# A change to a kernel

A Trainium2 kernel in Tile. Each change is traced through the code before it is run; then its result is given, and at the end why.

## The inputs

From the reference program:

~~~python
D_MODEL = 2048
BATCH = 1
SEQ = 256
DEPTH = 1
ATTN_HEADS = 8
HEAD_DIM = 128
ATTN_WIDTH = ATTN_HEADS * HEAD_DIM
REC_WIDTH = D_MODEL - ATTN_WIDTH
MIX_WIDTH = ATTN_WIDTH + REC_WIDTH
REC_BLOCKS = 8
REC_BLOCK = REC_WIDTH // REC_BLOCKS
CONV_WIDTH = 4
LRU_C = 8.0
IN_COLS = 3 * ATTN_WIDTH + 2 * REC_WIDTH
DILATED_PATTERNS = ((128, 1), (512, 4), (2048, 16))
ROPE_THETA = 10000.0
NEG_INF = -1e30
PEER_HEADS = 8
PEER_NKEYS = 128
PEER_EXPERTS = PEER_NKEYS * PEER_NKEYS
PEER_QDIM = 256
PEER_HALF = PEER_QDIM // 2
PEER_TOPK = 16
PEER_CHUNK = 128
DN_ALPHA = (2.0 * DEPTH) ** 0.25
DN_BETA = (8.0 * DEPTH) ** -0.25
LN_EPS = 1e-5
kernel_name = 'hymba_rglru_dilated_attn_peer'
_first_inputs = setup_inputs
_narrow_inputs = setup_inputs
~~~

The reference program's inputs, by name, type and shape:

~~~text
x: float32 [1, 256, 2048]
positions: int32 [1, 256]
w_in: float32 [1, 2048, 5120]
conv_w: float32 [1, 4, 1024]
conv_b: float32 [1, 1024]
rg_w_a: float32 [1, 8, 128, 128]
rg_b_a: float32 [1, 1024]
rg_w_x: float32 [1, 8, 128, 128]
rg_b_x: float32 [1, 1024]
lru_lambda: float32 [1, 1024]
gn_attn: float32 [1, 1024]
gn_rec: float32 [1, 1024]
w_out: float32 [1, 2048, 2048]
ln1_g: float32 [1, 2048]
ln1_b: float32 [1, 2048]
peer_wq: float32 [1, 2048, 2048]
peer_keys1: float32 [1, 128, 128]
peer_keys2: float32 [1, 128, 128]
peer_u: float32 [1, 16384, 2048]
peer_v: float32 [1, 16384, 2048]
ln2_g: float32 [1, 2048]
ln2_b: float32 [1, 2048]
~~~

## The kernel

This version passes the check below. Parts that the changes do not touch are left out, as marked.

~~~python
import math
from contextlib import ExitStack
import numpy as np
import concourse.bass as bass
import concourse.tile as tile
from concourse import mybir
from concourse._compat import with_exitstack
F32 = mybir.dt.float32
F32R = mybir.dt.float32r
F16 = mybir.dt.float16
I32 = mybir.dt.int32
U32 = mybir.dt.uint32
AF = mybir.ActivationFunctionType
ALU = mybir.AluOpType
AX = mybir.AxisListType
PSUM = bass.MemoryType.PSUM
P = 128
D = 2048
ND = D // P
T = 256
NT = T // P
H = 8
HD = 128
KTOP = 16
NK = 128
ALPHA = 2.0 ** 0.25
EPS = 1e-5
EPS_SCALED = EPS / math.sqrt(2.0)
MASK = -1e30
LOWEST = -3.0e38
CAND = [(a, b) for a in range(KTOP) for b in range(KTOP) if (a + 1) * (b + 1) <= KTOP]
NCAND = len(CAND)
CSEG = []
for _a in range(5):
    CSEG.append((sum((KTOP // (i + 1)) for i in range(_a)), _a, 1, KTOP // (_a + 1)))
CSEG.append((CSEG[-1][0] + CSEG[-1][3], 5, 3, 2))
CSEG.append((CSEG[-1][0] + 6, 8, 8, 1))
V_CONVW, V_CONVB, V_BA, V_BX, V_LAM, V_GNA, V_GNR, V_G1, V_B1 = 0, 32, 40, 48, 56, 64, 72, 80, 96
NVEC = 112
TWO_PI = 2.0 * math.pi
TURN_SCALE = float(np.nextafter(np.float32(TWO_PI), np.float32(0)))
PIECE_LOG = (20, 9, -2)
RND = 1.5 * 2.0 ** 23
GATE_SCALE = 2.0 ** 15
D0 = 48
LISTS = {"A": (0, D0, 28, 9, 38), "B": (D0, NK, 45, 16, 62)}
WQ_EVERY, WQ_TICK = 4, 2.0
U_EVERY, U_TICK, C_TICK, MIX_SPAN, M_EVERY, F_EVERY = 1000, 3.6, 2.6, 1.0, 1, 2
L_EVERY, L_TICK, M_TICK = 1000, 0.7, 1.0
PRE, HOTS, ROWS = 0, 4, 5
RAWS, HIS, LOS = 4, 4, 3
SEND_RATE, SEND_RATE_1 = 0.8, 0.25
def _turn_parts(scale):
    f = (scale / TWO_PI) % 1.0
    if f > 0.5:
        f -= 1.0
    hi = round(f * 2.0 ** 12) / 2.0 ** 12
    mid = round((f - hi) * 2.0 ** 24) / 2.0 ** 24
    lo = f - hi - mid
    return hi, mid, lo
@with_exitstack
def hybrid_layer_kernel(ctx: ExitStack, tc: tile.TileContext, t):
    nc = tc.nc
    dve, act, pool, pe = nc.vector, nc.scalar, nc.gpsimd, nc.tensor
    const = ctx.enter_context(tc.tile_pool(name="const", bufs=1))
    big = ctx.enter_context(tc.tile_pool(name="big", bufs=1))
    stream = ctx.enter_context(tc.tile_pool(name="stream", bufs=3))
    psum = ctx.enter_context(tc.tile_pool(name="psum", bufs=8, space=PSUM))
    dram = ctx.enter_context(tc.tile_pool(name="dram", bufs=1, space=bass.MemoryType.DRAM))
    def bank(name):
        return psum.tile([P, 512], F32, tag="ps", name=name)
    sides = []
    def side(gen, rate=None):
        sides.append([gen, 0.0, rate])
    def tick(n=1.0):
        for s in list(sides):
            s[1] += n if s[2] is None else s[2]
            while s[1] > 0:
                c = next(s[0], None)
                if c is None:
                    sides.remove(s)
                    break
                s[1] -= c
    def flush():
        while sides:
            tick()
    def load(src):
        raw = stream.tile([P, 1024], F32, tag="raw", name="raw", bufs=RAWS)
        nc.sync.dma_start(raw, src)
        return raw
    def weights(src, eng=None):
        return split(load(src), eng)
    def split(raw, eng=None):
        hi = stream.tile([P, 1024], F32R, tag="hi", name="hi", bufs=HIS)
        lo = stream.tile([P, 1024], F32R, tag="lo", name="lo", bufs=LOS)
        act.copy(hi, raw)
        (eng or dve).tensor_sub(lo, raw, hi.bitcast(F32))
        return hi, lo
    def mm3(out, ah, al, bh, bl, start, stop):
        pe.matmul(out, ah, bh, start=start, stop=False)
        pe.matmul(out, al, bh, start=False, stop=False)
        pe.matmul(out, ah, bl, start=False, stop=stop)
    xhl = big.tile([P, ND, 2, T], F32R, tag="act", name="xhl")
    def load_x(u):
        raw = load(t["xT"][u])
        hi = xhl[:, 4 * u:4 * u + 4, 0, :]
        r3 = raw.rearrange("p (d t) -> p d t", d=4)
        act.copy(hi, r3)
        dve.tensor_sub(xhl[:, 4 * u:4 * u + 4, 1, :], r3, hi.bitcast(F32))
    front = ExitStack()
    misc = front.enter_context(tc.tile_pool(name="misc", bufs=1))
    small = front.enter_context(tc.tile_pool(name="small", bufs=2))
    fr = front.enter_context(tc.tile_pool(name="front", bufs=1))
    def f8(shape, name, dt=F32):
        return fr.tile(shape, dt, tag="f8", name=name, bufs=11)
    ident = const.tile([P, P], F32, name="ident")
    identr = const.tile([P, P], F32R, name="identr")
    vec = const.tile([P, NVEC], F32, name="vec")
    keysT = const.tile([P, 2, NK], F32, name="keysT")
    iota = const.tile([P, NK], F32, name="iota")
    pidx = const.tile([P, 1], F32, name="pidx")
    mult_c = misc.tile([P, 384], F32, name="mult_c")
    bias_c = misc.tile([P, 384], F32, name="bias_c")
    pos_i = misc.tile([P, NT], I32, name="pos_i")
    freq = misc.tile([P, 64], F32, name="freq")
    rope = misc.tile([P, 2, NT, 2, 2, 64], F32, name="rope")
    def setup():
        pool.memset(ident, 1.0)
        pool.affine_select(ident, ident, pattern=[[-1, P]], compare_op=ALU.is_equal, fill=0.0, base=0,
                           channel_multiplier=1)
        pool.tensor_copy(identr, ident)
        pool.iota(iota, pattern=[[1, NK]], base=0, channel_multiplier=0, allow_small_or_imprecise_dtypes=True)
        pool.iota(pidx, pattern=[[0, 1]], base=0, channel_multiplier=1, allow_small_or_imprecise_dtypes=True)
        nc.sync.dma_start(pos_i, t["positions"])
        nc.sync.dma_start(freq, t["freq"].partition_broadcast(P))
# ... lines 136 to 140 left out
        pos_f = misc.tile([P, NT], F32, name="pos_f")
        dve.tensor_copy(pos_f, pos_i)
        RW = [P, NT, 64]
        ang, acc, piece, tr, rd, fine = (misc.tile(RW, F32, name=n) for n in
# ... lines 145 to 147 left out
        def wrap(x):
            dve.tensor_scalar(rd, x, RND, RND, op0=ALU.add, op1=ALU.subtract)
            dve.tensor_sub(x, x, rd)
        for j, lg in enumerate(PIECE_LOG):
            hi, mid, lo = _turn_parts(2.0 ** lg)
            m = RND * 2.0 ** lg
            inv = 2.0 ** -lg
            dve.tensor_scalar(piece, ang, m, m, op0=ALU.add, op1=ALU.subtract)
            dve.tensor_sub(ang, ang, piece)
            dst = acc if j == 0 else tr
            dve.tensor_scalar(dst, piece, hi * inv, None, op0=ALU.mult)
            wrap(dst)
# ... lines 160 to 177 left out
    def rsqrt(dst, src, scale, eps, post, pl, tag):
        w = list(src.shape)
        y = pl.tile(w, F32, tag=tag + "y", name="rs_y", bufs=1)
        q = pl.tile(w, F32, tag=tag + "q", name="rs_q", bufs=1)
        dve.tensor_scalar(y, src, scale, eps, op0=ALU.mult, op1=ALU.add)
        act.activation(q, y, AF.Sqrt, bias=0.0, scale=1.0)
        dve.reciprocal(dst, q)
        dve.tensor_tensor(q, dst, dst, op=ALU.mult)
        dve.tensor_tensor(q, q, y, op=ALU.mult)
        dve.tensor_scalar(q, q, -0.5 * post, 1.5 * post, op0=ALU.mult, op1=ALU.add)
        dve.tensor_tensor(dst, dst, q, op=ALU.mult)
# ... lines 189 to 192 left out
        ps = [bank(f"{name}{i}") for i in range(NT)]
# ... lines 194 to 205 left out
    def rotate(ps, which, half):
        dst = f8([P, 4, T], f"{'qk'[which]}T{half}")
        qkT[which, half] = dst
        rot = []
        for i in range(NT):
            src = ps[i].rearrange("p (h d) -> p h d", h=4)
            A = small.tile([P, 4, HD], F32, tag="ropeA", name="ropeA")
            B = small.tile([P, 4, HD], F32, tag="ropeB", name="ropeB", bufs=1)
# ... lines 214 to 228 left out
    PART = ((0, 128), (128, 384))
    def attend(half, ps):
# ... lines 231 to 236 left out
        for pair in range(2):
# ... lines 238 to 245 left out
            for h in hs:
                sc = scs[h]
                s = small.tile([P, 384], F32, tag="s", name="s")
                mx = small.tile([P, NT], F32, tag="mx", name="mx")
                p = small.tile([P, 384], F32, tag="p", name="p")
                den = small.tile([P, NT], F32, tag="den", name="den")
# ... lines 252 to 254 left out
                nmx = small.tile([P, NT], F32, tag="nmx", name="nmx")
# ... lines 256 to 268 left out
            for h in hs:
# ... lines 270 to 272 left out
                pT[h] = small.tile([P, 384], F32, tag="pT", name="pT")
# ... lines 274 to 287 left out
    def attn_mix():
        ssq = misc.tile([P, NT], F32, name="ssq")
        ra = misc.tile([P, NT], F32, name="ra")
# ... lines 291 to 301 left out
        for i in range(NT):
            for q in range(2):
# ... lines 304 to 306 left out
                raw = small.tile([P, 4, P], F32, tag="ropeA", name="mraw")
# ... lines 308 to 313 left out
    sp2 = const.tile([P, 8], F32, name="sp2")
    sp4 = const.tile([P, 8], F32, name="sp4")
    hb = const.tile([P, 16], F32, name="hb")
    ones = const.tile([P, P], F32, name="ones")
    def decay():
        lam = vec[:, V_LAM:V_LAM + 8]
        e1, e2, e3 = (misc.tile([P, 8], F32, name=n) for n in ("e1", "e2", "e3"))
# ... lines 321 to 323 left out
        act.activation(e1, e1, AF.Tanh, bias=0.0, scale=1.0 / 32.0)
# ... lines 325 to 344 left out
    def pair(ps, wh, wl, sl, m, dt):
        if dt:
            pe.matmul(ps[:, 0:T], wl[:, sl], m[:, dt, 0, :], start=False, stop=False)
        pe.matmul(ps, wh[:, sl], m[:, dt].rearrange("p a t -> p (a t)"), start=dt == 0, stop=dt == ND - 1)
        if not dt:
            pe.matmul(ps[:, 0:T], wl[:, sl], m[:, dt, 0, :], start=False, stop=False)
    def fold(dst, ps, pl):
        tmp = pl.tile([P, T], F32, tag="fold", name="fold")
        act.copy(tmp, ps[:, T:2 * T])
        dve.tensor_tensor(dst, ps[:, 0:T], tmp, op=ALU.add)
    wg = f8([P, 2, 8, P], "wg")
    rg = {}
    def inputs_of(n, ps):
        xr = small.tile([P, T], F32, tag="xr", name="xr")
# ... lines 359 to 367 left out
        gp = bank("gp")
# ... lines 369 to 378 left out
        nt = small.tile([P, T], F32, tag="xr", name="nt")
# ... lines 380 to 393 left out
    def gate_of(n, ps):
        ge, rec, sqp = rg["ge"], rg["rec"], rg["sqp"]
        fold(ge[:, n, :], ps, small)
        act.activation(ge[:, n, :], ge[:, n, :], AF.Gelu_apprx_tanh, bias=0.0, scale=1.0)
        yield 1
        dve.tensor_tensor(rec[:, n, :], rec[:, n, :], ge[:, n, :], op=ALU.mult)
        act.activation(sqp[:, n, :], rec[:, n, :], AF.Square, bias=0.0, scale=1.0)
        yield 1
        if n == 7:
            yield from rec_mix()
    mixR = []
    def rec_mix():
# ... lines 406 to 409 left out
        rr = misc.tile([P, T], F32, name="rr")
        rsqrt(rr, ssp[:, 0:T], 1.0 / (H * HD), EPS, 1.0 / ALPHA, small, "rr")
        yield 1
        for n in range(8):
            dve.scalar_tensor_tensor(rec[:, n, :], rec[:, n, :], vec[:, V_GNR + n:V_GNR + n + 1], rr,
                                     op0=ALU.mult, op1=ALU.mult)
            act.copy(mixR[0][:, n, :], rec[:, n, :])
            dve.tensor_sub(mixR[1][:, n, :], rec[:, n, :], mixR[0][:, n, :].bitcast(F32))
            if n % 2:
                yield 1
    side(setup())
    def recur(ns):
        for n in ns:
            ps = bank("rec")
            for q in range(2):
                wh, wl = weights(t["w_rec"][n, q])
                for j in range(8):
                    pair(ps, wh, wl, slice(j * P, (j + 1) * P), xhl, 8 * q + j)
                tick()
            side(inputs_of(n, ps) if n < 8 else gate_of(n - 8, ps))
    for half in range(2):
        for which in range(2):
            ps = project(3 * half + which, "qk"[which])
            side(rotate(ps, which, half))
            if half == 0 and which == 1:
                nc.sync.dma_start(wg, t["w_gate"])
                side(decay())
        ps = project(3 * half + 2, "v")
        if half:
            def both(ps=ps):
                yield from attend(1, ps)
                yield from attn_mix()
            side(both())
        else:
            side(attend(0, ps))
            for k in ("xc", "tA", "tI", "dd", "rec"):
                rg[k] = f8([P, 8, T], k)
        recur(range(4 * half, 4 * half + 4))
    for k in ("ge", "sqp"):
        rg[k] = f8([P, 8, T], k)
# ... lines 450 to 452 left out
    st = misc.tile([P, NT, 4, 6], F32, name="st")
    zp = {}
    def project_out(nch, part):
        if part == 0:
            zp[nch] = [bank(f"z{i}") for i in range(NT)]
        mix = mixA if part == 0 else mixR
        for g in range(4):
            wh, wl = weights(t["w_out"][nch, 4 * part + g])
            for i in range(NT):
                for j in range(2):
                    k = 2 * g + j
                    mm3(zp[nch][i], mix[0][:, k, i * P:(i + 1) * P], mix[1][:, k, i * P:(i + 1) * P],
                        wh[:, j * 512:(j + 1) * 512], wl[:, j * 512:(j + 1) * 512],
                        start=part == 0 and k == 0, stop=part == 1 and k == 7)
            tick()
        if part == 0:
            for i in range(NT):
                for j in range(4):
                    for hl in range(2):
                        pe.matmul(zp[nch][i][:, j * P:(j + 1) * P], xhl[:, 4 * nch + j, hl, i * P:(i + 1) * P],
                                  identr, start=False, stop=False)
    def evac_out(nch):
        for i in range(NT):
            dve.bn_stats(st[:, i, nch, :], zp[nch][i])
            act.copy(z[i][:, nch * 512:(nch + 1) * 512], zp[nch][i])
    project_out(0, 0)
    project_out(1, 0)
# ... lines 480 to 485 left out
    hT = big.tile([P, ND, 2, T], F32R, tag="act", name="hT")
    cf = []
    for i in range(NT):
        mv = small.tile([P, 2], F32, tag=f"mv{i}", name="mv")
        dve.bn_aggr(mv, st[:, i].rearrange("p a b -> p (a b)"))
        rs = small.tile([P, 1], F32, tag=f"rs{i}", name="rs")
        rsqrt(rs, mv[:, 1:2], 1.0, EPS_SCALED, 1.0, small, f"ln{i}")
        cf.append((mv[:, 0:1], rs))
    for q in range(4):
        for i in range(NT):
            sl = slice(q * 512, (q + 1) * 512)
            dve.tensor_scalar(z[i][:, sl], z[i][:, sl], cf[i][0], cf[i][1], op0=ALU.subtract, op1=ALU.mult)
            tp = bank("ztp")
            for j in range(4):
                pe.transpose(tp[:, j * P:(j + 1) * P], z[i][:, (4 * q + j) * P:(4 * q + j + 1) * P], ident)
            raw = small.tile([P, 4, P], F32, tag="ropeA", name="hraw")
            for j in range(4):
                dt = 4 * q + j
                act.activation(raw[:, j, :], tp[:, j * P:(j + 1) * P], AF.Identity,
                               bias=vec[:, V_B1 + dt:V_B1 + dt + 1], scale=vec[:, V_G1 + dt:V_G1 + dt + 1])
            hi = hT[:, 4 * q:4 * q + 4, 0, i * P:(i + 1) * P]
            dve.tensor_copy(hi, raw)
            dve.tensor_sub(hT[:, 4 * q:4 * q + 4, 1, i * P:(i + 1) * P], raw, hi.bitcast(F32))
    front.close()
    rt = ctx.enter_context(tc.tile_pool(name="route", bufs=1))
    gather = ctx.enter_context(tc.tile_pool(name="gather", bufs=ROWS))
    low = ExitStack()
    gpool = low.enter_context(tc.tile_pool(name="gpool", bufs=1))
    Gs = gpool.tile([P, NK, P], F32, name="Gs")
    Gd = dram.tile([NK, P, T], F32, name="Gd")
    scratch = Gs.rearrange("p a b -> p (a b)")
    sco = scratch[:, 0:16 * T].rearrange("p (r t) -> p r t", r=16)
    ex = scratch[:, 16 * T:16 * T + 6 * P].rearrange("p (i c h k) -> p i c h k", i=NT, c=3, h=H)
    slot = rt.tile([P, 2, T], F16, name="slot")
    gate = rt.tile([P, 2, T], F16, name="gate")
    irep = rt.tile([P, NK, 4], F16, name="irep")
    iotab = rt.tile([P, NK], F16, name="iotab")
    upper = rt.tile([P, NK], F32, name="upper")
    pick = rt.tile([P, 4, P], F16, name="pick")
    quarter = rt.tile([P, 1], F32, name="quarter")
    def tables():
        pool.iota(irep, pattern=[[1, NK], [0, 4]], base=0, channel_multiplier=0,
                  allow_small_or_imprecise_dtypes=True)
        pool.tensor_copy(iotab, iota)
        pool.affine_select(upper, ones, pattern=[[1, NK]], compare_op=ALU.is_gt, fill=0.0, base=0,
                           channel_multiplier=-1)
        dve.tensor_scalar(quarter, pidx, 1.0 / 32.0, -15.5 / 32.0, op0=ALU.mult, op1=ALU.add)
        dve.tensor_scalar(quarter, quarter, RND, RND, op0=ALU.add, op1=ALU.subtract)
        m32 = rt.tile([P, 4, 32], F32, tag="qf", name="m32")
        pool.iota(m32, pattern=[[0, 4], [1, 32]], base=0, channel_multiplier=0,
                  allow_small_or_imprecise_dtypes=True)
        for b in range(4):
            dve.tensor_scalar(pick[:, b, :], m32.rearrange("p a b -> p (a b)"), 32.0 * b, pidx, op0=ALU.add,
                              op1=ALU.is_equal)
        yield 1.5
    def top16(vals, idx, s):
        dve.max(vals[:, 0:8], s)
        dve.max_index(idx[:, 0:8], vals[:, 0:8], s)
        dve.match_replace(s, vals[:, 0:8], s, LOWEST)
        dve.max(vals[:, 8:16], s)
        dve.max_index(idx[:, 8:16], vals[:, 8:16], s)
    def scores(gq, ps):
        r0 = 4 * gq
        for j in range(4):
            qf = rt.tile([P, T], F32, tag="qf", name="qf")
            fold(qf, ps[j], rt)
            yield 0.4
            if j % 2 == 0:
                sc = bank("ks")
            for i in range(NT):
                c0 = (2 * (j % 2) + i) * NK
                pe.matmul(sc[:, c0:c0 + NK], qf[:, i * P:(i + 1) * P], keysT[:, j % 2, :], start=True, stop=True)
            if j % 2:
                act.copy(sco[:, r0 + j - 1:r0 + j + 1, :], sc.rearrange("p (j k) -> p j k", j=2))
        ready.add(gq)
    def choose(gq):
        r0 = 4 * gq
        G4 = NT * 2
        vals = rt.tile([P, G4, 2, KTOP], F32, tag="vals", name="vals")
        idx = rt.tile([P, G4, 2, KTOP], U32, tag="idx", name="idx")
        for i in range(NT):
            for j in range(4):
                g4, f = 2 * i + j // 2, j % 2
                top16(vals[:, g4, f], idx[:, g4, f], sco[:, r0 + j, i * P:(i + 1) * P])
                yield 0.65
        idf = rt.tile([P, G4, 2, KTOP], F32, tag="idf", name="idf")
        dve.tensor_copy(idf, idx)
        dve.tensor_scalar(idf[:, :, 0, :], idf[:, :, 0, :], float(NK), None, op0=ALU.mult)
        cs = rt.tile([P, G4, NCAND], F32, tag="cs", name="cs")
        ce = rt.tile([P, G4, NCAND], F32, tag="ce", name="ce")
        for dst, src in ((cs, vals), (ce, idf)):
            for off, a0, na, nb in CSEG:
                dve.tensor_tensor(dst[:, :, off:off + na * nb].rearrange("p h (a b) -> p h a b", a=na),
                                  src[:, :, 0, a0:a0 + na].unsqueeze(3).to_broadcast([P, G4, na, nb]),
                                  src[:, :, 1, 0:nb].unsqueeze(2).to_broadcast([P, G4, na, nb]), op=ALU.add)
            yield 1.0
        top = rt.tile([P, G4, KTOP], F32, tag="top", name="top")
        pos = rt.tile([P, G4, KTOP], U32, tag="idx", name="pos")
        for g4 in range(G4):
            top16(top[:, g4], pos[:, g4], cs[:, g4])
            yield 0.55
        pf = rt.tile([P, G4, KTOP], F32, tag="vals", name="pf")
        dve.tensor_copy(pf, pos)
        gt = rt.tile([P, G4, KTOP], F32, tag="gt", name="gt")
        dve.tensor_tensor(gt, top, top[:, :, 0:1].to_broadcast([P, G4, KTOP]), op=ALU.subtract)
        act.activation(gt, gt, AF.Exp, bias=0.0, scale=1.0)
        eid = rt.tile([P, G4, KTOP], F32, tag="idf", name="eid")
        for g4 in range(G4):
            for s8 in range(0, KTOP, 4):
                shp = [P, 4, NCAND]
                eq = rt.tile(shp, F32, tag="eq", name="eq", bufs=2)
                dve.tensor_tensor(eq, iota[:, 0:NCAND].unsqueeze(1).to_broadcast(shp),
                                  pf[:, g4, s8:s8 + 4].unsqueeze(2).to_broadcast(shp), op=ALU.is_equal)
                dve.tensor_tensor(eq, eq, ce[:, g4, :].unsqueeze(1).to_broadcast(shp), op=ALU.mult)
                yield 0.55
                dve.tensor_reduce(eid[:, g4, s8:s8 + 4], eq, axis=AX.X, op=ALU.add)
                yield 0.28
        den = rt.tile([P, G4], F32, tag="gden", name="gden")
        dve.tensor_reduce(den, gt, axis=AX.X, op=ALU.add)
        dve.tensor_scalar(den, den, ALPHA / GATE_SCALE, None, op0=ALU.mult)
        dve.reciprocal(den, den)
        for i in range(NT):
            hs = slice(2 * gq, 2 * gq + 2)
            g2 = slice(2 * i, 2 * i + 2)
            dve.tensor_tensor(ex[:, i, 2, hs], gt[:, g2], den[:, g2].unsqueeze(2).to_broadcast([P, 2, KTOP]),
                              op=ALU.mult)
            dve.tensor_scalar(ex[:, i, 0, hs], eid[:, g2], 1.0 / NK, -63.5 / NK, op0=ALU.mult, op1=ALU.add)
            dve.tensor_scalar(ex[:, i, 0, hs], ex[:, i, 0, hs], RND, RND, op0=ALU.add, op1=ALU.subtract)
            dve.scalar_tensor_tensor(ex[:, i, 1, hs], ex[:, i, 0, hs], -float(NK), eid[:, g2],
                                     op0=ALU.mult, op1=ALU.add)
        yield 1.5
    def slots():
        for i in range(NT):
            tp = bank("stp")
            for c in range(3):
                pe.transpose(tp[:, c * P:(c + 1) * P], ex[:, i, c].rearrange("p h k -> p (h k)"), ident)
            sl = slice(i * P, (i + 1) * P)
            act.copy(slot[:, :, sl], tp[:, 0:256].rearrange("p (a t) -> p a t", a=2))
            rest = rt.tile([P, P], F32, tag="qf", name="rest")
            act.copy(gate[:, 0, sl], tp[:, 256:384])
            dve.tensor_sub(rest, tp[:, 256:384], gate[:, 0, sl])
            act.copy(gate[:, 1, sl], rest)
        yield 1.5
    G_SHAPE = [P, NK, 4]
    done = set()
    def across(x):
        return x.unsqueeze(1).to_broadcast(G_SHAPE)
    def spread(half, count, gates):
        wait = []
        def finish():
            t0, oa, ob, parts = wait.pop(0)
            if gates:
                gp = bank("gp2")
            for j in range(4):
                if gates:
                    for x in range(2):
                        pe.matmul(gp[:, j * NK:(j + 1) * NK], ob[:, :, j], parts[x][:, :, j], start=x == 0,
                                  stop=x == 1)
                if count:
                    pe.matmul(cnt["ps"][:, half * NK:(half + 1) * NK], ob[:, :, j], oa[:, :, j],
                              start=t0 + j == 0, stop=t0 + j == P - 1)
            if gates:
                act.activation(Gs[:, :, t0:t0 + 4].rearrange("p i t -> p t i"),
                               gp.rearrange("p (t i) -> p t i", t=4), AF.Copy, bias=0.0, scale=1.0 / GATE_SCALE)
        for t0 in range(0, P, 4):
            sl = slice(half * P + t0, half * P + t0 + 4)
            oa = rt.tile(G_SHAPE, F16, tag="ta", name="oa", bufs=HOTS)
            ob = rt.tile(G_SHAPE, F16, tag="tb", name="ob", bufs=HOTS)
            dve.tensor_tensor(oa, irep, across(slot[:, 0, sl]), op=ALU.is_equal)
            dve.tensor_tensor(ob, irep, across(slot[:, 1, sl]), op=ALU.is_equal)
            if len(wait) > HOTS - 2:
                finish()
            yield 0.7
            parts = []
            for x in range(2 if gates else 0):
                pt = rt.tile(G_SHAPE, F16, tag=f"tp{x}", name=f"part{x}", bufs=HOTS)
                dve.tensor_tensor(pt, oa, across(gate[:, x, sl]), op=ALU.mult)
                parts.append(pt)
            wait.append((t0, oa, ob, parts))
            if gates:
                yield 0.7
        while wait:
            finish()
            yield 0.7
    def send(half):
        for c in range(0, NK, 8):
            tc.keep_in_program_order(act.dma_start(
                Gd[c:c + 8, :, half * P:(half + 1) * P].rearrange("i p t -> p i t"), Gs[:, c:c + 8, :]))
            yield 1.0
        done.add(("sent", half))
    lists = {}
    for which, (lo, hi, t0_end, t1_start, tiles) in LISTS.items():
        lists[which] = dict(lo=lo, hi=hi, t0_end=t0_end, t1_start=t1_start, tiles=tiles,
                            idx=const.tile([P, tiles], I32, name=f"lidx{which}"),
                            valid=const.tile([P, tiles], F32, name=f"valid{which}"))
    idx4 = const.tile([P, 4, lists["B"]["tiles"]], I32, name="idx4")
    bad = const.tile([P, 8], F32, name="bad")
    flag = const.tile([P, 1], I32, name="flag")
    def listing(which):
        L = lists[which]
        lo, hi, TL = L["lo"], L["hi"], L["tiles"]
        C = hi - lo
        cls = rt.tile([P, 3, C], F32, tag="cls", name="cls")
        run = rt.tile([P, 3, C], F32, tag="run", name="run")
        pp = rt.tile([P, 2, C], F32, tag="pp", name="pp")
        dve.tensor_scalar(pp, cnt["ps"][:, 0:2 * NK].rearrange("p (a i) -> p a i", a=2)[:, :, lo:hi], 0.0, None,
                          op0=ALU.is_gt)
        dve.tensor_tensor(cls[:, 1], pp[:, 0], pp[:, 1], op=ALU.mult)
# ... lines 694 to 697 left out
        tot = rt.tile([P, 4], F32, tag="tot", name="tot")
        dve.memset(tot, 0.0)
        dve.tensor_copy(tot[:, 0:3], run[:, :, C - 1])
        yield 1.5
        bp = bank("base")
        pe.matmul(bp[:, 0:4], upper, tot, start=True, stop=True)
        pe.matmul(bp[:, 4:8], ones, tot, start=True, stop=True)
        base = rt.tile([P, 8], F32, tag="base", name="base")
        act.copy(base, bp[:, 0:8])
        na, nb, n_c = base[:, 4:5], base[:, 5:6], base[:, 6:7]
        dve.tensor_tensor(nb, na, nb, op=ALU.add)
# ... lines 709 to 722 left out
        atb = rt.tile([P, C], F16, tag="atb", name="atb")
        pkb = rt.tile([P, C], F16, tag="pkb", name="pkb")
# ... lines 725 to 728 left out
        yield 3.5
        lp = bank("list")
        wait = []
        def finish():
            c0, om, ok = wait.pop(0)
            for j in range(4):
                pe.matmul(lp[:, 0:2 * TL], om[:, :, j], ok[:, :, :, j].rearrange("p a k -> p (a k)"),
                          start=c0 + j == 0, stop=c0 + j == C - 1)
        for c0 in range(0, C, 4):
            sl = slice(c0, c0 + 4)
            shp = [P, TL, 4]
            om = rt.tile(G_SHAPE, F16, tag="ta", name="om", bufs=HOTS)
            eq = rt.tile(shp, F16, tag="tb", name="eqk", bufs=HOTS)
            ok = rt.tile([P, 2, TL, 4], F16, tag="tp0", name="ok", bufs=HOTS)
# ... lines 743 to 745 left out
            dve.tensor_scalar(ok[:, 1], eq, pidx, None, op0=ALU.mult)
            wait.append((c0, om, ok))
            if len(wait) > 1:
                finish()
            yield 1.0
        finish()
        yield 1.0
        lf = rt.tile([P, 2, TL], F32, tag="cls", name="lf")
        act.copy(lf, lp[:, 0:2 * TL].rearrange("p (a k) -> p a k", a=2))
        if which == "B":
            lfb = rt.tile([P, 2, TL], F16, tag="atb", name="lfb")
            dve.tensor_copy(lfb, lf)
            ip = bank("idx4")
            for b in range(4):
                pe.matmul(ip[:, 2 * b * TL:2 * (b + 1) * TL], pick[:, b, :], lfb.rearrange("p a k -> p (a k)"),
                          start=True, stop=True)
            q4 = rt.tile([P, 4, 2, TL], F32, tag="run", name="q4")
            act.copy(q4.rearrange("p b a k -> p (b a k)"), ip[:, 0:8 * TL])
            dve.scalar_tensor_tensor(q4[:, :, 0], q4[:, :, 0], float(NK), q4[:, :, 1], op0=ALU.mult, op1=ALU.add)
            dve.tensor_scalar(idx4, q4[:, :, 0], 4.0, quarter, op0=ALU.mult, op1=ALU.add)
        dve.scalar_tensor_tensor(lf[:, 0], lf[:, 0], float(NK), lf[:, 1], op0=ALU.mult, op1=ALU.add)
        dve.tensor_copy(L["idx"], lf[:, 0])
        yield 1.5
        done.add(which)
    def route():
        yield from tables()
        for gq in range(4):
            while gq not in ready:
                yield 2.6
            yield from choose(gq)
        yield from slots()
        cnt["ps"] = bank("count")
        done.add("chosen")
        yield from spread(0, True, True)
        side(send(0), SEND_RATE)
        yield from spread(1, True, False)
        yield from listing("B")
        yield from listing("A")
        while ("sent", 0) not in done:
            yield 2.6
        yield from spread(1, False, True)
        side(send(1), SEND_RATE_1)
        for c in range(1, 6):
            dve.tensor_tensor(bad[:, 0:1], bad[:, 0:1], bad[:, c:c + 1], op=ALU.max)
        dve.tensor_copy(flag, bad[:, 0:1])
        while ("sent", 1) not in done:
            yield 2.6
    cnt = {}
    ready = set()
    unit = 0
    def relief(every):
        nonlocal unit
        unit += 1
        return None if unit % every == 0 else pool
    side(route())
    for gq in range(4):
        ps = [bank(f"q{j}") for j in range(4)]
        for g in range(8):
            wh, wl = weights(t["wq"][gq, g], relief(WQ_EVERY))
            for d in range(2):
                for j in range(4):
                    pair(ps[j], wh, wl, slice(d * 512 + j * P, d * 512 + (j + 1) * P), hT, 2 * g + d)
            tick(WQ_TICK)
        side(scores(gq, ps))
    Ad = {"A": dram.tile([D0, P, T], F32, name="AdA"),
          "B": dram.tile([lists["B"]["tiles"], P, T], F32, name="AdB")}
    halves = [[i for i in range(NT) if (k < lists["B"]["t0_end"], k >= lists["B"]["t1_start"])[i]]
              for k in range(lists["B"]["tiles"])]
    def project_u(ps, wh, wl, q, hv):
        for j in range(8):
            sl = slice(j * P, (j + 1) * P)
            dt = 8 * q + j
            if len(hv) == 2:
                pe.matmul(ps[:, 0:T], wh[:, sl], hT[:, dt, 0, :], start=dt == 0, stop=False)
                pe.matmul(ps[:, 0:T], wh[:, sl], hT[:, dt, 1, :], start=False, stop=False)
                pe.matmul(ps[:, 0:T], wl[:, sl], hT[:, dt, 0, :], start=False, stop=dt == ND - 1)
            else:
                ts = slice(hv[0] * P, (hv[0] + 1) * P)
                if dt:
                    pe.matmul(ps[:, 0:P], wl[:, sl], hT[:, dt, 0, ts], start=False, stop=False)
                pe.matmul(ps[:, 0:T], wh[:, sl], hT[:, dt, :, ts], start=dt == 0, stop=dt == ND - 1)
                if not dt:
                    pe.matmul(ps[:, 0:P], wl[:, sl], hT[:, dt, 0, ts], start=False, stop=False)
    def activate(ps, dst, hv):
        av = rt.tile([P, T], F32, tag="av", name="av", bufs=3)
        if len(hv) == 2:
            act.activation(av, ps[:, 0:T], AF.Gelu_apprx_tanh, bias=0.0, scale=1.0)
            act.dma_start(dst, av)
        else:
            tmp = rt.tile([P, P], F32, tag="half", name="half", bufs=2)
            act.copy(tmp, ps[:, P:T])
            dve.tensor_tensor(tmp, ps[:, 0:P], tmp, op=ALU.add)
            act.activation(av[:, 0:P], tmp, AF.Gelu_apprx_tanh, bias=0.0, scale=1.0)
            act.dma_start(dst[:, hv[0] * P:(hv[0] + 1) * P], av[:, 0:P])
    def dense(k, every):
        ps = bank("u")
        for q in range(2):
            wh, wl = weights(t["u"][k, q], relief(every))
            project_u(ps, wh, wl, q, (0, 1))
            if "B" in done and len(todo) > 4 * len(order) - 4 * AHEAD:
                fetch(1)
            tick(M_TICK if "A" in done else U_TICK if "chosen" in done else C_TICK)
        activate(ps, Ad["A"][k], (0, 1))
    fetched = {}
    todo = []
    def fetch(n=1):
        while n and todo:
            k, b = todo.pop(0)
            if b == 0:
                fetched[k] = gather.tile([P, D], F32, tag="row", name="ug")
            pool.indirect_dma_start(out=fetched[k][:, b * 512:(b + 1) * 512], out_offset=None, in_=t["un"],
                                    in_offset=bass.IndirectOffsetOnAxis(ap=idx4[:, b, k:k + 1], axis=0))
            n -= 1
    def listed(k, n):
        ps = bank("u")
        src = fetched.pop(k).rearrange("p (b x j) -> p x b j", b=4, x=ND)
        for q in range(2):
            raw = stream.tile([P, 1024], F32, tag="raw", name="raw", bufs=RAWS)
            dve.transpose(raw.rearrange("p (x b j) -> p x b j", x=8, b=4), src[:, 8 * q:8 * q + 8])
            wh, wl = split(raw, pool if (2 * n + q) % L_EVERY == L_EVERY - 1 else None)
            project_u(ps, wh, wl, q, halves[k])
            fetch(2)
            tick(L_TICK)
        activate(ps, Ad["B"][k], halves[k])
    def spaced(a, b):
        return [x for _, _, x in sorted([((i + 0.5) / len(a), 0, x) for i, x in enumerate(a)] +
                                        [((i + 0.5) / len(b), 1, x) for i, x in enumerate(b)], key=lambda y: y[:2])]
    def by_class(t0_end, t1_start, tiles, a=1.0, b=1.0):
        keyed = [((k + 0.5) / t1_start * a, k) for k in range(t1_start)]
        keyed += [((k + 0.5) / (t0_end - t1_start) * b, t1_start + k) for k in range(t0_end - t1_start)]
        return keyed + [((k + 0.5) / (tiles - t0_end), t0_end + k) for k in range(tiles - t0_end)]
    b = lists["B"]
    single = [k for k in range(b["tiles"]) if len(halves[k]) == 1]
    whole = [k for k in range(b["tiles"]) if len(halves[k]) == 2]
    order = spaced(single, whole)
    todo += [(k, b) for k in order for b in range(4)]
    AHEAD = ROWS - 1
    k = 0
    while k < PRE or k < D0 and len(todo) > 4 * len(order) - 4 * AHEAD:
        dense(k, (F_EVERY if "B" in done else U_EVERY) if "chosen" in done else 1000)
        k += 1
    while "B" not in done:
        tick(U_TICK)
    fetch(max(0, 4 * AHEAD - (4 * len(order) - len(todo))))
    for n, j in enumerate(spaced(order, [("dense", x) for x in range(k, D0)])):
        if isinstance(j, tuple):
            dense(j[1], M_EVERY)
        else:
            listed(j, n)
    flush()
    low.close()
    vp = ctx.enter_context(tc.tile_pool(name="vp", bufs=1))
    identw = vp.tile([P, 4, P], F32R, name="identw")
# ... lines 899 to 909 left out
    fin = vp.tile([P, 4, D], F32, tag="fin", name="fin", bufs=1)
# ... lines 911 to 916 left out
    def users(which, k):
        L = lists[which]
        return [i for i in range(NT) if (k < L["t0_end"], k >= L["t1_start"])[i]]
# ... lines 920 to 922 left out
    st2 = rt.tile([P, NT, 4, 6], F32, name="st2")
    def settle(i):
        for j in range(4):
            dve.bn_stats(st2[:, i, j, :], yb[i][j])
            act.copy(fin[:, i, j * 512:(j + 1) * 512], yb[i][j])
    def finish(i, stats, y):
        mv = rt.tile([P, 2], F32, tag="mv2", name="mv2", bufs=2)
        dve.bn_aggr(mv, stats[:, i].rearrange("p a b -> p (a b)"))
        rs = rt.tile([P, 1], F32, tag="rs2", name="rs2", bufs=2)
        rsqrt(rs, mv[:, 1:2], 1.0, EPS_SCALED, 1.0, rt, "l2")
        for m in range(4):
            sl = slice(m * 512, (m + 1) * 512)
            dve.scalar_tensor_tensor(y[:, i, sl], y[:, i, sl], mv[:, 0:1], fin[:, 2, sl],
                                     op0=ALU.subtract, op1=ALU.mult)
            dve.scalar_tensor_tensor(y[:, i, sl], y[:, i, sl], rs, fin[:, 3, sl], op0=ALU.mult, op1=ALU.add)
            if m % 2:
                sl = slice((m - 1) * 512, (m + 1) * 512)
                nc.sync.dma_start(t["out"][i * P:(i + 1) * P, sl], y[:, i, sl])
    for n, (which, k) in enumerate(order):
        L = lists[which]
        use = users(which, k)
        cols = slice(use[0] * P, (use[-1] + 1) * P)
        vr = gather.tile([P, D], F32, tag="row", name="vr")
        off = bass.IndirectOffsetOnAxis(ap=L["idx"][:, k:k + 1], axis=0)
        pool.indirect_dma_start(out=vr, out_offset=None, in_=t["v"], in_offset=off)
        gr = vp.tile([P, T], F32, tag="gr", name="gr", bufs=3)
        pool.indirect_dma_start(out=gr, out_offset=None, in_=Grows, in_offset=off)
        ar = vp.tile([P, T], F32, tag="ar", name="ar", bufs=3)
# ... lines 951 to 954 left out
        wr = vp.tile([P, T], F32, tag="wr", name="wr", bufs=2)
        dve.scalar_tensor_tensor(wr[:, cols], gr[:, cols], L["valid"][:, k:k + 1], ar[:, cols], op0=ALU.mult,
                                 op1=ALU.mult)
        wh = vp.tile([P, T], F32R, tag="vwh", name="vwh", bufs=2)
        wl = vp.tile([P, T], F32R, tag="vwl", name="vwl", bufs=2)
# ... lines 960 to 973 left out
    with tc.If(need > 0):
# ... lines 975 to 986 left out
        with tc.For_i(0, NK, 1) as it:
# ... lines 988 to 991 left out
            wr = vp.tile([P, T], F32, tag="wr", name="dwr", bufs=2)
            act.activation(wr, ps[:, 0:T], AF.Gelu_apprx_tanh, bias=0.0, scale=1.0)
            gr = vp.tile([P, T], F32, tag="gr", name="dgr", bufs=3)
            nc.sync.dma_start(gr, Gd[bass.ds(it, 1)].rearrange("a p d -> (a p) d"))
            dve.tensor_tensor(wr, wr, gr, op=ALU.mult)
            vr = gather.tile([P, D], F32, tag="row", name="dvr")
# ... lines 998 to 1021 left out
    def cols512(a):
        n = a.shape[1] // 512
        return a.reshape(8, 2, P, n, 512).transpose(3, 0, 2, 1, 4).reshape(n, 8, P, 1024)
# ... lines 1025 to 1031 left out
    def cv(a):
        return a.reshape(-1, P).T
# ... lines 1034 to 1043 left out
def kernel(**inputs):
# ... lines 1045 to 1048 left out
    aps = {k: nc.dram_tensor(k, a.shape, mybir.dt.from_np(a.dtype), kind="ExternalInput").ap()
           for k, a in arrays.items()}
    aps["out"] = nc.dram_tensor("out", (T, D), F32, kind="ExternalOutput").ap()
# ... lines 1052 to 1057 left out
~~~

## The check

Each version is built for the chip and then run in the instruction-level simulator with its race detector on. The run must end, and the outputs must be finite and agree with the reference within bounds. A version can fail by a data race, a semaphore race, a deadlock, NaN or inf, wrong values, a read of memory that it has not written, or a refusal by the build. The simulator fills memory that was never written with NaN and refuses most reads of bytes that still belong to an earlier tile. Tile gives a tile its slot at its first write; tiles of one tag take their slots in the order in which the code first writes them, while other ready work may be reordered; a deadlock over slots is found when the kernel is built.

## Change 1, to the kernel above

~~~diff
--- before.py
+++ after.py
@@ -46,7 +46,9 @@
 LISTS = {"A": (0, D0, 28, 9, 38), "B": (D0, NK, 45, 16, 62)}
 WQ_EVERY, WQ_TICK = 4, 2.0
 U_EVERY, U_TICK, C_TICK, MIX_SPAN, M_EVERY, F_EVERY = 1000, 3.6, 2.6, 1.0, 1, 2
-L_EVERY, L_TICK, M_TICK = 1000, 0.7, 1.0
+L_EVERY, L_TICK, M_TICK = 1000, 0.5, 2.0
+STAGED = 64
+CHOICE = [(0, None), (1, None), (2, 0), (3, 0), (2, 1), (3, 1)]
 PRE, HOTS, ROWS = 0, 4, 5
 RAWS, HIS, LOS = 4, 4, 3
 SEND_RATE, SEND_RATE_1 = 0.8, 0.25
@@ -558,14 +560,15 @@
             if j % 2:
                 act.copy(sco[:, r0 + j - 1:r0 + j + 1, :], sc.rearrange("p (j k) -> p j k", j=2))
         ready.add(gq)
-    def choose(gq):
+    def choose(gq, half=None):
         r0 = 4 * gq
-        G4 = NT * 2
+        tiles = range(NT) if half is None else [half]
+        G4 = len(tiles) * 2
         vals = rt.tile([P, G4, 2, KTOP], F32, tag="vals", name="vals")
         idx = rt.tile([P, G4, 2, KTOP], U32, tag="idx", name="idx")
-        for i in range(NT):
+        for n, i in enumerate(tiles):
             for j in range(4):
-                g4, f = 2 * i + j // 2, j % 2
+                g4, f = 2 * n + j // 2, j % 2
                 top16(vals[:, g4, f], idx[:, g4, f], sco[:, r0 + j, i * P:(i + 1) * P])
                 yield 0.65
         idf = rt.tile([P, G4, 2, KTOP], F32, tag="idf", name="idf")
@@ -578,7 +581,7 @@
                 dve.tensor_tensor(dst[:, :, off:off + na * nb].rearrange("p h (a b) -> p h a b", a=na),
                                   src[:, :, 0, a0:a0 + na].unsqueeze(3).to_broadcast([P, G4, na, nb]),
                                   src[:, :, 1, 0:nb].unsqueeze(2).to_broadcast([P, G4, na, nb]), op=ALU.add)
-            yield 1.0
+            yield 0.8
         top = rt.tile([P, G4, KTOP], F32, tag="top", name="top")
         pos = rt.tile([P, G4, KTOP], U32, tag="idx", name="pos")
         for g4 in range(G4):
@@ -604,69 +607,74 @@
         dve.tensor_reduce(den, gt, axis=AX.X, op=ALU.add)
         dve.tensor_scalar(den, den, ALPHA / GATE_SCALE, None, op0=ALU.mult)
         dve.reciprocal(den, den)
-        for i in range(NT):
+        for n, i in enumerate(tiles):
             hs = slice(2 * gq, 2 * gq + 2)
-            g2 = slice(2 * i, 2 * i + 2)
+            g2 = slice(2 * n, 2 * n + 2)
             dve.tensor_tensor(ex[:, i, 2, hs], gt[:, g2], den[:, g2].unsqueeze(2).to_broadcast([P, 2, KTOP]),
                               op=ALU.mult)
             dve.tensor_scalar(ex[:, i, 0, hs], eid[:, g2], 1.0 / NK, -63.5 / NK, op0=ALU.mult, op1=ALU.add)
             dve.tensor_scalar(ex[:, i, 0, hs], ex[:, i, 0, hs], RND, RND, op0=ALU.add, op1=ALU.subtract)
             dve.scalar_tensor_tensor(ex[:, i, 1, hs], ex[:, i, 0, hs], -float(NK), eid[:, g2],
                                      op0=ALU.mult, op1=ALU.add)
-        yield 1.5
-    def slots():
-        for i in range(NT):
-            tp = bank("stp")
-            for c in range(3):
-                pe.transpose(tp[:, c * P:(c + 1) * P], ex[:, i, c].rearrange("p h k -> p (h k)"), ident)
-            sl = slice(i * P, (i + 1) * P)
-            act.copy(slot[:, :, sl], tp[:, 0:256].rearrange("p (a t) -> p a t", a=2))
-            rest = rt.tile([P, P], F32, tag="qf", name="rest")
-            act.copy(gate[:, 0, sl], tp[:, 256:384])
-            dve.tensor_sub(rest, tp[:, 256:384], gate[:, 0, sl])
-            act.copy(gate[:, 1, sl], rest)
-        yield 1.5
+        yield 0.7 * len(tiles)
+    def slots(i):
+        tp = bank("stp")
+        for c in range(3):
+            pe.transpose(tp[:, c * P:(c + 1) * P], ex[:, i, c].rearrange("p h k -> p (h k)"), ident)
+        sl = slice(i * P, (i + 1) * P)
+        act.copy(slot[:, :, sl], tp[:, 0:256].rearrange("p (a t) -> p a t", a=2))
+        rest = rt.tile([P, P], F32, tag="qf", name="rest")
+        act.copy(gate[:, 0, sl], tp[:, 256:384])
+        dve.tensor_sub(rest, tp[:, 256:384], gate[:, 0, sl])
+        act.copy(gate[:, 1, sl], rest)
+        yield 0.8
     G_SHAPE = [P, NK, 4]
     done = set()
     def across(x):
         return x.unsqueeze(1).to_broadcast(G_SHAPE)
-    def spread(half, count, gates):
+    def spread(half, staged):
         wait = []
+        stage = []
         def finish():
             t0, oa, ob, parts = wait.pop(0)
-            if gates:
-                gp = bank("gp2")
+            gp = bank("gp2")
             for j in range(4):
-                if gates:
-                    for x in range(2):
-                        pe.matmul(gp[:, j * NK:(j + 1) * NK], ob[:, :, j], parts[x][:, :, j], start=x == 0,
-                                  stop=x == 1)
-                if count:
-                    pe.matmul(cnt["ps"][:, half * NK:(half + 1) * NK], ob[:, :, j], oa[:, :, j],
-                              start=t0 + j == 0, stop=t0 + j == P - 1)
-            if gates:
-                act.activation(Gs[:, :, t0:t0 + 4].rearrange("p i t -> p t i"),
-                               gp.rearrange("p (t i) -> p t i", t=4), AF.Copy, bias=0.0, scale=1.0 / GATE_SCALE)
+                for x in range(2):
+                    pe.matmul(gp[:, j * NK:(j + 1) * NK], ob[:, :, j], parts[x][:, :, j], start=x == 0, stop=x == 1)
+                pe.matmul(cnt["ps"][:, half * NK:(half + 1) * NK], ob[:, :, j], oa[:, :, j], start=t0 + j == 0,
+                          stop=t0 + j == P - 1)
+            if t0 < staged:
+                if t0 % 16 == 0:
+                    stage.append(gather.tile([P, NK, 16], F32, tag="row", name="stage"))
+                dst = stage[-1][:, :, t0 % 16:t0 % 16 + 4]
+            else:
+                dst = Gs[:, :, t0:t0 + 4]
+            act.activation(dst.rearrange("p i t -> p t i"), gp.rearrange("p (t i) -> p t i", t=4), AF.Copy, bias=0.0,
+                           scale=1.0 / GATE_SCALE)
         for t0 in range(0, P, 4):
             sl = slice(half * P + t0, half * P + t0 + 4)
             oa = rt.tile(G_SHAPE, F16, tag="ta", name="oa", bufs=HOTS)
             ob = rt.tile(G_SHAPE, F16, tag="tb", name="ob", bufs=HOTS)
+            if t0 == staged:
+                while staged and ("sent", 0) not in done:
+                    yield 2.6
             dve.tensor_tensor(oa, irep, across(slot[:, 0, sl]), op=ALU.is_equal)
             dve.tensor_tensor(ob, irep, across(slot[:, 1, sl]), op=ALU.is_equal)
             if len(wait) > HOTS - 2:
                 finish()
             yield 0.7
             parts = []
-            for x in range(2 if gates else 0):
+            for x in range(2):
                 pt = rt.tile(G_SHAPE, F16, tag=f"tp{x}", name=f"part{x}", bufs=HOTS)
                 dve.tensor_tensor(pt, oa, across(gate[:, x, sl]), op=ALU.mult)
                 parts.append(pt)
             wait.append((t0, oa, ob, parts))
-            if gates:
-                yield 0.7
+            yield 0.7
         while wait:
             finish()
             yield 0.7
+        for n, x in enumerate(stage):
+            act.copy(Gs[:, :, 16 * n:16 * n + 16], x)
     def send(half):
         for c in range(0, NK, 8):
             tc.keep_in_program_order(act.dma_start(
@@ -769,22 +777,21 @@
         done.add(which)
     def route():
         yield from tables()
-        for gq in range(4):
+        for gq, half in CHOICE:
             while gq not in ready:
                 yield 2.6
-            yield from choose(gq)
-        yield from slots()
-        cnt["ps"] = bank("count")
-        done.add("chosen")
-        yield from spread(0, True, True)
-        side(send(0), SEND_RATE)
-        yield from spread(1, True, False)
+            yield from choose(gq, half)
+            if half is not None and (gq, half) == max(x for x in CHOICE if x[1] == half):
+                yield from slots(half)
+                if half == 0:
+                    cnt["ps"] = bank("count")
+                    done.add("chosen")
+                    yield from spread(0, 0)
+                    side(send(0), SEND_RATE)
+        yield from spread(1, STAGED)
         yield from listing("B")
+        side(send(1), SEND_RATE_1)
         yield from listing("A")
-        while ("sent", 0) not in done:
-            yield 2.6
-        yield from spread(1, False, True)
-        side(send(1), SEND_RATE_1)
         for c in range(1, 6):
             dve.tensor_tensor(bad[:, 0:1], bad[:, 0:1], bad[:, c:c + 1], op=ALU.max)
         dve.tensor_copy(flag, bad[:, 0:1])
~~~

### Trace

1. The diff, hunk by hunk.
 - Constants: L_TICK 0.5, M_TICK 2.0, new STAGED = 64 and the list CHOICE.
 - `choose(gq, half)`: handles both token tiles or one; G4 is 4 or 2; touches tags vals, idx, idf, cs, ce, top, gt, eq, gden and reads and changes `sco`, writes `ex`. Yield amounts change.
 - `slots(i)`: one token tile per call; a bank `stp`, `slot`, `gate`, tag qf.
 - `spread(half, staged)`: always counts and always makes gates; tokens below `staged` go to tiles of tag "row" in `gather`, the rest to `Gs`; closing copies from the stage to `Gs`.
 - `route()`: `spread(0, 0)` now sits inside the choice loop; the third spread pass is gone; `send(1)` starts before listing A.

2. Shapes in `choose`. With half = 1, `tiles = [1]`, so G4 = 2. First trip n = 0, i = 1: g4 is 0 or 1, and the source is `sco[:, r0 + j, 128:256]`. At the end `g2 = slice(0, 2)` and `ex[:, 1, 2, hs]` is [P, 2, 16], matching `gt[:, 0:2]`. With half = None the values are the old ones. Tags shared by tiles of both sizes are sized to the larger. The shapes close.

3. Control in `route`. `max(x for x in CHOICE if x[1] == half)` compares only tuples with that half, so None is never compared with a number. For half 0 it gives (3, 0), for half 1 it gives (3, 1). The traced sequence is: choose 0, choose 1, choose(2, 0), choose(3, 0), slots(0), spread(0, 0), side(send(0)), choose(2, 1), choose(3, 1), slots(1), spread(1, 64).

4. Stage tiles. Is there room in tag "row"? [P, 128, 16] fp32 is 2048 × 4 = 8192 bytes, the size of a [P, D] row. t0 = 0, 16, 32, 48 each append one, so four of ROWS = 5 slots are used. `fetch` is called only once "B" is in `done`, after the closing copies `act.copy(Gs[:, :, 16 * n:16 * n + 16], x)` are written. Each tile has 4 × 4 tokens written before its copy: t0 = 0, 4, 8, 12 for the first. No slot cycle appears.

5. Does spread(1, 64) overwrite `Gs` before send(0) has read it? At t0 = 64 the loop yields until `("sent", 0)` is in `done`. The finishes still waiting then are for t0 = 52, 56, 60, or thereabouts, all below 64 and so staged. The first direct write, t0 = 64, and the closing copies are both written after all 16 sends. send(0) runs on its own rate of 0.8 per tick, so the yields let it advance. This closes.

6. The count bank. `cnt["ps"]` is made before spread(0, 0), with start at t0 + j == 0 of each half; the second half's group opens after the first one's stop. The Trainium skill's PSUM page says `first_mm` clears bits over the bank and not data, and the first half's sum is complete by then, so its data remains. One of eight banks is held longer; slots(1) and the projections need one each at a time. This closes.

7. What memory do `sco` and `ex` occupy? `scratch = Gs.rearrange("p a b -> p (a b)")`, `sco = scratch[:, 0:16 * T]`, that is elements 0..4095, and `ex = scratch[:, 16 * T:16 * T + 6 * P]`, elements 4096..4863. Both are views of `Gs`, whose element (i, t) lies at 128·i + t. Hence `sco` is Gs i = 0..31, and `ex` is i = 32..37. The diff leaves these lines alone.

8. Is anything in those views still needed when spread(0, 0) writes `Gs`? With staged = 0, `t0 < staged` is false on all 32 trips, so `dst = Gs[:, :, t0:t0 + 4]`: t0 = 0, a middle 64, the last 124. All 128 tokens of all 128 i are written, so all of elements 0..16383. Afterwards choose(2, 1) reads `sco[:, 8, 128:256]`, elements 2176..2303, which is exactly Gs[:, 17, :]. The scores there are gone; gates are read instead. Likewise `ex[:, 1, :, 0:4]`, written by choose(0) and choose(1) and not read until slots(1), has been replaced by gates. Tile orders these accesses as written, and all the bytes were written within one tile, so neither a race nor an unwritten read is reported. The routing of tokens 128..255 is wrong on every schedule.

9. Does the damage stay finite? `top16` changes its source: `dve.match_replace(s, vals[:, 0:8], s, LOWEST)` with LOWEST = -3.0e38. So choose(2, 1) writes -3.0e38 to eight positions per partition of Gs[:, 17, :], then of i = 19, 21, 23; choose(3, 1) does i = 25..31 odd. Are these written before send(0) reads them? `side(send(0), SEND_RATE)` only appends to `sides`; the running tick iterates over `list(sides)`, a copy. The route generator goes straight on into choose(2, 1), since 2 is already in `ready`, and the first top16 precedes its first yield. So the replacement in i = 17 is written before even the send with c = 0, and the send with c = 16 (i = 16..23) carries it to Gd. This is certain.

10. Follow -3.0e38 through. Gd row (17, p) has it at about eight tokens of half 0, whichever they are, zeros included. Expert rows that are in list A (i < 48) are gathered into `gr`, and `wr = gr * valid * ar` multiplies by the Gelu activation. Any |ar| above about 1.13 overflows at once; a smaller one leaves numbers around 1e36 to 1e38, which the products with `v` sum into `yb`. `dve.bn_stats(st2[:, i, j, :], yb[i][j])` then forms a variance of values whose square is past 3.4e38, so inf. In `rsqrt`, y = inf gives sqrt inf, reciprocal 0, and `q * y` is 0 × inf = NaN. About 63 percent of experts would be picked by half 0 if picks were spread evenly, so some poisoned rows are listed. The branch under `need` also reads Gd, and does not avoid it. The lines of `listing` left out do not alter Gd.

11. Weighing. The slots, the stage, the count bank and the send order close. The certain fault is that spread(0, 0) and the later choices share the bytes of `Gs`. It gives wrong routing for tokens 128..255, but the stronger effect is -3.0e38 sent out as gates for tokens 0..127, which should overflow in the final normalisation. The forecast is NaN or inf; finite wrong values are the alternative should the huge numbers somehow miss the listed rows.

Verdict before the run: it produces NaN or inf (chance of passing: 3 in 100).

### Result

The version produced NaN or inf.

~~~text
NonfiniteError: wr_14369 has 67 nonfinite elements, 0.2044677734375%
~~~

## Trying a fix

Steps 8 to 10 find the fault. `wr_14369` is their `wr` product: 67 nonfinite of [128, 256] = 32768 elements is 0.2044677734375%. The scores and `ex` must outlive `spread(0, 0)` outside `Gs`; the idle tag "row" has room for both.

~~~diff
--- before.py
+++ after.py
@@ -516,7 +516,6 @@
     Gs = gpool.tile([P, NK, P], F32, name="Gs")
     Gd = dram.tile([NK, P, T], F32, name="Gd")
-    scratch = Gs.rearrange("p a b -> p (a b)")
-    sco = scratch[:, 0:16 * T].rearrange("p (r t) -> p r t", r=16)
-    ex = scratch[:, 16 * T:16 * T + 6 * P].rearrange("p (i c h k) -> p i c h k", i=NT, c=3, h=H)
+    sco = [gather.tile([P, 8, T], F32, tag="row", name=f"sco{n}") for n in range(2)]
+    ex = gather.tile([P, NT, 3, H, KTOP], F32, tag="row", name="ex")
     slot = rt.tile([P, 2, T], F16, name="slot")
     gate = rt.tile([P, 2, T], F16, name="gate")
@@ -548,5 +547,5 @@
         dve.max_index(idx[:, 8:16], vals[:, 8:16], s)
     def scores(gq, ps):
-        r0 = 4 * gq
+        r0 = 4 * (gq % 2)
         for j in range(4):
             qf = rt.tile([P, T], F32, tag="qf", name="qf")
@@ -559,8 +558,8 @@
                 pe.matmul(sc[:, c0:c0 + NK], qf[:, i * P:(i + 1) * P], keysT[:, j % 2, :], start=True, stop=True)
             if j % 2:
-                act.copy(sco[:, r0 + j - 1:r0 + j + 1, :], sc.rearrange("p (j k) -> p j k", j=2))
+                act.copy(sco[gq // 2][:, r0 + j - 1:r0 + j + 1, :], sc.rearrange("p (j k) -> p j k", j=2))
         ready.add(gq)
     def choose(gq, half=None):
-        r0 = 4 * gq
+        r0 = 4 * (gq % 2)
         tiles = range(NT) if half is None else [half]
         G4 = len(tiles) * 2
@@ -570,5 +569,5 @@
             for j in range(4):
                 g4, f = 2 * n + j // 2, j % 2
-                top16(vals[:, g4, f], idx[:, g4, f], sco[:, r0 + j, i * P:(i + 1) * P])
+                top16(vals[:, g4, f], idx[:, g4, f], sco[gq // 2][:, r0 + j, i * P:(i + 1) * P])
                 yield 0.65
         idf = rt.tile([P, G4, 2, KTOP], F32, tag="idf", name="idf")
~~~

Three row slots hold two 8192-byte score tiles and the 3072-byte `ex`, so `Gs` holds only gates and no space is added. Their last reads, in `choose(3, 1)` and `slots(1)`, precede the first stage tile, so the four stage tiles find slots and no cycle forms. The remaining risks are a left-out use of `scratch`, and a fault in staging or listing that the overflow hid; both look small. Chance of passing: 88 in 100.

The patched version passed the check.

The pass bears out the forecast: `sco` and `ex` outlive `spread(0, 0)`, no slot cycle formed, and no hidden fault showed in staging or listing. The patch cures the overlap and keeps the split choice, the staging and the early sends. With five slots and three choice tiles, at least two of the four stage tiles reuse slots of the choice tiles, whose last reads come earlier. The patched version was not run on a chip.

## Why change 1 failed

The deciding rule comes from the code: views of one tile share its bytes, and ordering the accesses as written does not preserve a value that later code still needs. In the kernel before the change, all four `choose` calls and `slots` preceded the first spread, so nothing in the views was live when gates overwrote them. A chip would be harmed: the same ordered writes and fp32 product occur there, though no chip was run.

The trace in hindsight. The forecast was right, and steps 7 to 9 decided it. The message agrees with the remark in step 10, "Any |ar| above about 1.13 overflows at once".

Step 11 is false where it says the values "should overflow in the final normalisation": the reported tensor is the product formed before `yb` and `bn_stats`. The result settles the doubt whether the huge numbers miss the listed rows; they did not.

The second effect named, wrong routing of tokens 128..255, has the same source, and the patched version lacks it because scores and choices no longer lie in `Gs`. The path from `Gd` to `gr` rests on `Grows`, whose definition is left out, so that link is likely and not read from a printed line.

To carry over. When a change interleaves phases that ran one after another, list every view carved from a shared tile and check that no value is overwritten before its last read, neither the view's by a write of the tile nor the tile's by a write through the view. Follow sentinels such as -3.0e38 to whatever later reads those bytes.
